# A change to a kernel

A Trainium2 kernel in Tile for eight cores. Each change is traced through the code before it is run; then its result is given, and at the end why.

## The inputs

From the reference program:

~~~python
D_MODEL = 2048
BATCH = 1
SEQ = 256
DEPTH = 1
CHUNK = 64
N_META = 16
D_MIX = D_MODEL
D_POOL = D_MIX // 2
POOL_WINDOWS = (2, 4, 8, 16)
N_POOL_GROUPS = len(POOL_WINDOWS)
POOL_GROUP = D_POOL // N_POOL_GROUPS
D_ATT = D_MIX - D_POOL
HEAD_DIM = 128
N_HEADS = D_ATT // HEAD_DIM
D_IN = D_POOL + 3 * D_ATT + N_HEADS
D_FF = ((8 * D_MODEL // 3 + 255) // 256) * 256
Q_BLOCK = 128
EPS = 1e-6
kernel_name = "hymba_pool_fox_macaron_block"
_drawn_inputs = setup_float32
def setup_float32(seed: int = 0) -> dict:
    key = jax.random.key(0)
    ks = jax.random.split(key, 20)
    f32 = jnp.float32
    def nrm(k, shape, s):
        return jax.random.normal(k, shape, f32) * s
    def gain(k, shape):
        return 1.0 + 0.05 * jax.random.normal(k, shape, f32)
    return {
        "x": jax.random.normal(ks[0], (BATCH, SEQ, D_MODEL), f32),
        "meta_tokens": nrm(ks[1], (N_META, D_MODEL), 1.0),
        "ffn1_norm": gain(ks[2], (DEPTH, D_MODEL)),
        "ffn1_w_gate": nrm(ks[3], (DEPTH, D_MODEL, D_FF), D_MODEL ** -0.5),
        "ffn1_w_up": nrm(ks[4], (DEPTH, D_MODEL, D_FF), D_MODEL ** -0.5),
        "ffn1_w_down": nrm(ks[5], (DEPTH, D_FF, D_MODEL), D_FF ** -0.5),
        "mix_norm": gain(ks[6], (DEPTH, D_MODEL)),
        "w_in": nrm(ks[7], (DEPTH, D_MODEL, D_IN), D_MODEL ** -0.5),
        "b_forget": jax.random.uniform(ks[8], (DEPTH, N_HEADS), f32, minval=1.0, maxval=5.0),
        "q_norm": gain(ks[9], (DEPTH, HEAD_DIM)),
        "k_norm": gain(ks[10], (DEPTH, HEAD_DIM)),
        "pool_w": nrm(ks[11], (DEPTH, N_POOL_GROUPS, POOL_GROUP, POOL_GROUP), POOL_GROUP ** -0.5),
        "pool_scale": 1.0 + 0.1 * jax.random.normal(ks[12], (DEPTH, D_POOL), f32),
        "w_out": nrm(ks[13], (DEPTH, D_MIX, D_MODEL), D_MIX ** -0.5),
        "ffn2_norm": gain(ks[14], (DEPTH, D_MODEL)),
        "ffn2_w_gate": nrm(ks[15], (DEPTH, D_MODEL, D_FF), D_MODEL ** -0.5),
        "ffn2_w_up": nrm(ks[16], (DEPTH, D_MODEL, D_FF), D_MODEL ** -0.5),
        "ffn2_w_down": nrm(ks[17], (DEPTH, D_FF, D_MODEL), D_FF ** -0.5),
    }
def setup_float32(seed=0):
    import zlib
    import numpy as np
    out = dict(_drawn_inputs(seed))
    spreads = {}
    factors = {'q_norm': 6.121, 'k_norm': 6.045, 'ffn2_norm': 3.357}
    for name, (base, spread) in spreads.items():
        noise = np.random.default_rng([zlib.crc32(name.encode()), seed]).standard_normal(out[name].shape)
        drawn = base * np.exp(spread * noise) if base else spread * noise
        out[name] = __import__('jax').numpy.asarray(drawn.astype(out[name].dtype))
    for name, factor in factors.items():
        out[name] = (out[name] * factor).astype(out[name].dtype)
    return out
def setup_inputs():
    return {k: jnp.asarray(v).astype(jnp.bfloat16) for k, v in setup_float32(0).items()}
~~~

## The kernel

This version passes the check below. Parts that the changes do not touch are left out, as marked.

~~~python
import ml_dtypes
import numpy as np
import concourse.bass as bass
import concourse.tile as tile
from concourse import masks, mybir
from concourse.kernels.custom_comms.operand import get_peer_info
from concourse.libnrt import PhysicalAddress, logical_to_physical_core_id
BF = mybir.dt.bfloat16
F32 = mybir.dt.float32
F32R = mybir.dt.float32r
AF = mybir.ActivationFunctionType
OP = mybir.AluOpType
ET = mybir.EngineType
CORES = ("core_a", "core_b", "hbm")
GROUPS = [list(range(8))]
D = 2048
T = 272
NM = 16
S = 256
FF = 704
EPS = 1e-6
BIG = 1e30
KT = 16
HO = (0, 144)
HW = (144, 128)
LN_EXP = "natural_log_exp_and_others"
SILU = "silu_and_others"
def input_shard_spec():
    return {
        "ffn1_w_gate": (None, None, CORES),
        "ffn1_w_up": (None, None, CORES),
        "ffn1_w_down": (None, CORES, None),
        "ffn2_w_gate": (None, None, CORES),
        "ffn2_w_up": (None, None, CORES),
        "ffn2_w_down": (None, None, CORES),
        "w_out": (None, None, CORES),
        "pool_w": (None, ("core_a", "core_b"), None, "hbm"),
        "pool_scale": (None, CORES),
    }
def _tables():
    bf = ml_dtypes.bfloat16
    q = np.arange(128)[:, None]
    k = np.arange(T)[None, :]
    mask = np.zeros((128, 144 + T), np.float32)
    mask[:, 0:144] = np.where(k <= NM + q, 0.0, BIG)[:, 0:144]
    mask[:, 144:] = np.where(k <= 144 + q, 0.0, BIG)
    full = np.zeros((8, T, S), np.float32)
    sel = np.zeros((8, 72, 384), np.float32)
    for core in range(8):
        w = (2, 4, 8, 16)[core // 2]
        for j in range(S):
            t = j + NM
            full[core, t - w + 1 : t + 1, j] += 1.0 / w
            full[core, t, j] -= 1.0
        for r in range(8):
            sel[core, r * 9 + 8, 0:128] = 1.0
            sel[core, r * 9 + core, 128:256] = 1.0
            sel[core, r * 9 + 8, 256:384] = 128.0 * EPS / D
    band = np.zeros((8, 128, 4, 128), np.float32)
    band[:, :, 0] = full[:, 0:128, 0:128]
    band[:, :, 1] = full[:, 128:256, 0:128]
    band[:, :, 2] = full[:, 128:256, 128:256]
    band[:, 0:16, 3] = full[:, 256:272, 128:256]
    return mask.astype(bf), band.astype(bf), sel
def kernel(tc, ins, outs):
    nc = tc.nc
    with tc.manual_schedule(engines={ET.PE, ET.Activation, ET.DVE, ET.SP}):
        _body(tc, nc, ins, outs[0])
def _body(tc, nc, ins, out):
    pe, dve, act, pool, sp = nc.tensor, nc.vector, nc.scalar, nc.gpsimd, nc.sync
    pid = sp.partition_id()
    pidp = pool.partition_id()
    mask, band, sel = _tables()
    d_mask = nc.inline_tensor(mask, name="mask_tab")
    d_band = nc.inline_tensor(band, name="band_tab")
    d_sel = nc.inline_tensor(sel, name="sel_tab")
    SYNC = mybir.DependencyInfo(mybir.DependencyClass.Sync, mybir.DependencyReason.DATA)
    last = []
    small = []
    def wload(o, i, after=None, depth=3, q=None):
        x = (q or sp).dma_start(out=o, in_=i)
        if depth and len(last) >= depth:
            tc.add_manual_dep(x.ins, last[-depth].ins.name, SYNC, reason="pace")
        if after is not None:
            tc.add_manual_dep(x.ins, after.ins.name, SYNC, reason="turn")
        last.append(x)
    def sload(o, i):
        small.append((o, i))
    def sflush(after):
        for o, i in small:
            x = pool.dma_start(out=o, in_=i)
            tc.add_manual_dep(x.ins, after.ins.name, SYNC, reason="turn")
        small.clear()
    with (
        tc.sbuf_pool(name="sb", bufs=1) as sb,
        tc.sbuf_pool(name="wk", bufs=2) as wk,
        tc.psum_pool(name="ps", bufs=6) as ps,
        tc.psum_pool(name="pt", bufs=2) as pt,
    ):
        early = sb.tile([128, 1024 + 4 * T], BF, name="early", tag="late")
        xrow = early[:, 0:1024].rearrange("p (b d) -> p b d", b=2)
        xL = early[:, 1024:].rearrange("p (k t) -> p k t", k=4)
        xmeta = sb.tile([16, 512], BF, name="xmeta", tag="lateh")
        xsl = sb.tile([128, 2, 256], BF, name="xsl")
        xslm = sb.tile([16, 256], BF, name="xslm")
        nrm = sb.tile([16, 128], BF, name="nrm")
        xv = ins["x"][0].rearrange("(b p) d -> p b d", p=128)
        wload(xrow, xv[:, :, 0:512], depth=0, q=act)
        wload(nrm[:], ins["ffn1_norm"][0].rearrange("(k p) -> k p", p=128), depth=0, q=act)
        wload(xmeta[:], ins["meta_tokens"][:, 0:512], depth=0, q=act)
        wload(xsl[:], ins["x"][0, :, bass.ds(pid * 256, 256)].rearrange("(b p) d -> p b d", p=128), depth=0)
        wload(xslm[:], ins["meta_tokens"][:, bass.ds(pid * 256, 256)], depth=0)
        act.preload_act_table_set(LN_EXP)
        hidr = sb.tile([128, 40 * S], BF, name="hidr")
        warm = hidr[:, 0:512]
        dve.memset(warm, 0.0)
        ident = sb.tile([128, 128], BF, name="ident")
        masks.make_identity(nc, ident[:])
        ident = ident[:]
        ones = sb.tile([128, 128], BF, name="ones")
        dve.memset(ones[:], 1.0)
        onesf = sb.tile([128, 128], F32R, name="onesf")
        dve.memset(onesf[:].bitcast(F32), 1.0)
        epst = sb.tile([128, 1], F32, name="epst")
        dve.memset(epst[:], EPS)
        eps2 = sb.tile([128, 1], F32, name="eps2")
        dve.memset(eps2[:], EPS * EPS)
        wf = sb.tile([128, 2, 128], BF, name="wf")
        dve.memset(wf[:], 0.0)
        sq1 = sb.tile([128, 128], BF, name="sq1")
        dve.memset(sq1[:], 0.0)
        dve.memset(sq1[:, 8:9], 1.0)
        pidd = dve.partition_id()
        gu = {}
        def gu_tiles(n):
            gu[n] = [sb.tile([128, 4, 2 * FF], BF, name=f"{n}_gu{c}", tag=f"wgu{c}") for c in range(4)]
            g = ins[n + "_w_gate"][0].rearrange("(k p) f -> p k f", p=128)
            u = ins[n + "_w_up"][0].rearrange("(k p) f -> p k f", p=128)
            return g, u
        g1_, u1_ = gu_tiles("ffn1")
        for kk in (slice(0, 2), slice(2, 4)):
            wload(gu["ffn1"][0][:, kk, 320:FF], g1_[:, kk, 320:FF], depth=0)
            wload(gu["ffn1"][0][:, kk, FF + 320 :], u1_[:, kk, 320:FF], depth=0)
        rows = sb.tile([16, 128], BF, name="rows")
        dve.memset(rows[:], 0.0)
        wd1 = sb.tile([128, 5, D], BF, name="wd1", tag="wd1")
        wd1h = sb.tile([128, 1280], BF, name="wd1h", tag="wd1h")
        def load_rest(turn):
            for c in range(1, 4):
                for kk in (slice(0, 2), slice(2, 4)):
                    kd = slice(c * 4 + kk.start, c * 4 + kk.stop)
                    wload(gu["ffn1"][c][:, kk, 320:FF], g1_[:, kd, 320:FF], turn if c == 1 and kk.start == 0 else None, depth=0)
                    wload(gu["ffn1"][c][:, kk, FF + 320 :], u1_[:, kd, 320:FF], depth=0)
            for c in range(4):
                kd = slice(c * 4, c * 4 + 4)
                wload(gu["ffn1"][c][:, :, FF : FF + 320], u1_[:, kd, 0:320], depth=0)
            for c in range(2):
                kd = slice(c * 4, c * 4 + 4)
                wload(gu["ffn1"][c][:, :, 0:320], g1_[:, kd, 0:320], depth=0)
            sload(wf[:, :, 0:8], ins["w_in"][0, bass.ds(pidp * 256, 256), 4096:4104].rearrange("(m p) f -> p m f", p=128))
            for c in range(2, 4):
                kd = slice(c * 4, c * 4 + 4)
                wload(gu["ffn1"][c][:, :, 0:320], g1_[:, kd, 0:320], depth=0)
            sload(rows[0:2, :], ins["mix_norm"][0, bass.ds(pidp * 256, 256)].rearrange("(m p) -> m p", p=128))
            sload(rows[2:4, :], ins["ffn2_norm"][0, bass.ds(pidp * 256, 256)].rearrange("(m p) -> m p", p=128))
            sload(rows[4:5, :], ins["q_norm"][:, :])
            sload(rows[5:6, :], ins["k_norm"][:, :])
            sload(rows[6:7, :], ins["pool_scale"][:, :])
            wd1v = ins["ffn1_w_down"][0]
            wload(wd1h[0:64, 0:768], wd1v[640:704, 0:768], depth=0)
            wload(wd1h[64:128, 0:768], wd1v[640:704, 768:1536], depth=0)
            wload(wd1h[0:64, 768:1280], wd1v[640:704, 1536:2048], depth=0)
            for j in (3, 4, 0, 1, 2):
                wload(wd1[:, j], wd1v[j * 128 : j * 128 + 128], depth=0)
        def dn_tiles(n, tag):
            return (
                sb.tile([128, 5, 8, 256], BF, name=tag, tag=tag),
                sb.tile([128, 4, 256], BF, name=tag + "h", tag=tag + "h"),
            )
        def load_dn(n, tiles):
            w = ins[n + "_w_down"][0].rearrange("(r f) c -> f r c", r=8)
            for j in (3, 4, 0, 1, 2):
                for r in (slice(0, 4), slice(4, 8)):
                    wload(tiles[0][:, j, r], w[j * 128 : j * 128 + 128, r])
            wload(tiles[1][0:64], w[640:704, 0:4])
            wload(tiles[1][64:128], w[640:704, 4:8])
        bfr = sb.tile([1, 1], BF, name="bfr")
        sload(bfr[:], ins["b_forget"][:, bass.ds(pidp, 1)])
        selt = sb.tile([72, 384], F32R, name="selt")
        sload(selt[:], d_sel[bass.ds(pidp, 1), :, :].rearrange("o p t -> p (o t)"))
        maskt = sb.tile([128, 144 + T], BF, name="maskt")
        sload(maskt[:], d_mask[:, :])
        bandt = sb.tile([128, 4, 128], BF, name="bandt")
        sload(bandt[:], d_band[bass.ds(pidp, 1), :, :, :].rearrange("o p b t -> p (o b) t"))
        def warmup(n):
            for _ in range(n):
                p = ps.tile([128, 512], F32, name="pwarm", tag="acc")
                pe.matmul(p[:], warm[:, 0:128], warm, start=True, stop=True)
        warmup(6)
        gT = sb.tile([128, 16], F32, name="gT")
        p0 = pt.tile([128, 16], BF, name="p0", tag="t")
        pe.transpose(p0[:], nrm[:], ident[0:16, 0:16])
        dve.tensor_copy(gT[:], p0[:])
        xT = sb.tile([128, KT, T], BF, name="xT", tag="xT")
        def pmeta():
            p0 = pt.tile([128, 4, 16], BF, name="pmeta", tag="t")
            for k in range(4):
                pe.transpose(p0[:, k, :], xmeta[:, k * 128 : k * 128 + 128], ident[0:16, 0:16])
            dve.tensor_tensor(xL[:, :, 0:16], p0[:], gT[:, 0:4].unsqueeze(2).to_broadcast([128, 4, 16]), op=OP.mult)
        def trans(k, fill=0):
            ks = slice(k * 128, k * 128 + 128)
            p = pt.tile([128, S], BF, name="ptx", tag="t")
            pe.transpose(p[:, 0:128], xrow[:, 0, ks], ident)
            pe.transpose(p[:, 128:256], xrow[:, 1, ks], ident)
            warmup(fill)
            if k % 2 == 0:
                dve.tensor_scalar(xL[:, k, 16:], p[:], gT[:, k : k + 1], None, op0=OP.mult)
            else:
                act.activation(xL[:, k, 16:], p[:], AF.Copy, scale=gT[:, k : k + 1])
        def gcol(i):
            return 640 if i < 0 else i * 128
        def ucol(i):
            return 768 + i * 128
        colA = [gcol(3), gcol(4), ucol(2), ucol(3), ucol(4)]
        accA = []
        def mm_step(k):
            rhs = xL[:, k, :] if k < 4 else xT[:, k, :]
            for i, col in enumerate(colA):
                pe.matmul(accA[i][:], gu["ffn1"][k // 4][:, k % 4, col : col + 128], rhs, start=k == 0, stop=k == KT - 1)
        h0T = sb.tile([128, 2, T], BF, name="h0T")
        hgs = sb.tile([128, 2, T], BF, name="hgs")
        sqs = sb.tile([128, 2, T], BF, name="sqs")
        gown = sb.tile([128, 2], F32, name="gown")
        stx = sb.tile([8, T], F32R, name="stx")
        dve.tensor_copy(gown[:], gT[:, bass.ds(pidd * 2, 2)])
        rb1 = sb.tile([128, T], F32, name="rb1")
        with tc.collective(replica_groups=GROUPS, shared_outs=[xT[:], stx[:]], sems=3) as cx:
            po = ps.tile([128, 2, T], BF, name="pown", tag="acc")
            def own():
                for m in range(2):
                    ms = slice(m * 128, m * 128 + 128)
                    pe.transpose(po[:, m, 0:16], xslm[:, ms], ident[0:16, 0:16])
                    pe.transpose(po[:, m, 16:144], xsl[:, 0, ms], ident)
                    pe.transpose(po[:, m, 144:272], xsl[:, 1, ms], ident)
                dve.tensor_scalar(hgs[:, 0, :], po[:, 0], gown[:, 0:1], None, op0=OP.mult)
                tg = act.activation(hgs[:, 1, :], po[:, 1], AF.Copy, scale=gown[:, 1:2])
                for m in range(2):
                    dst = xT[:].rearrange("p (r m) t -> p m r t", m=2)[:, m]
                    inc = cx.remote_dma_broadcast_einops(dst, hgs[:, m, :], remote_sem=cx.sems[m], repeat="R p f -> S p R f")
                    cx.wait_inc(cx.sems[m], inc, acquire=[dst])
                return tg
            def own_stat():
                dve.tensor_copy(h0T[:], po[:])
                act.activation(sqs[:], h0T[:], AF.Square)
                p = pt.tile([128, T], F32, name="pstx", tag="t")
                for m in range(2):
                    pe.matmul(p[:], ones[:], sqs[:, m, :], start=m == 0, stop=m == 1)
                sts = wk.tile([1, T], F32R, name="stsx", tag="stsx", bufs=1)
                stsx = act.copy(sts[:], p[0:1, :])
                inc = cx.remote_dma_broadcast_einops(stx[:], sts[:], remote_sem=cx.sems[2], repeat="R p f -> S (R p) f")
                cx.wait_inc(cx.sems[2], inc, acquire=[stx[:]])
                return stsx
            turn = own()
            load_rest(turn)
            trans(0, 1)
            trans(1)
            pmeta()
            accA += [ps.tile([128, T], F32, name=f"accA{i}", tag="acc") for i in range(5)]
            mm_step(0)
            trans(2)
            mm_step(1)
            trans(3)
            turn = own_stat()
            sflush(turn)
            mm_step(2)
            mm_step(3)
            for k in range(4, 13):
                mm_step(k)
            prb = pt.tile([128, T], F32, name="prb", tag="t")
            pe.matmul(prb[:], onesf[0:8, :], stx[:], start=True, stop=True)
            act.activation(rb1[:], prb[:], AF.Ln, scale=1.0 / D, bias=epst[:, 0:1])
            act.activation(rb1[:], rb1[:], AF.Exp, scale=-0.5)
            act.preload_act_table_set(SILU)
            for k in range(13, 16):
                mm_step(k)
        lo, hi = slice(0, 64), slice(64, 128)
        def proj(n, col, rhs, W, ks=range(KT), p=None):
            if p is None:
                p = ps.tile([128, W], F32, name="pgu", tag="acc")
            for k in ks:
                pe.matmul(p[:], gu[n][k // 4][:, k % 4, col : col + 128], rhs(k), start=k == ks_first, stop=k == ks_last)
            return p
        ks_first, ks_last = 0, KT - 1
        def sw(cc, dst, src, sem):
            inc = cc.remote_dma_broadcast_einops(dst, src, remote_sem=sem, repeat="R p f -> S p R f")
            cc.wait_inc(sem, inc, acquire=[dst])
            return cc.last_trigger
        def ranks(arm):
            rank, node = arm.logical % 8, arm.node_id_4
            return rank, lambda r: PhysicalAddress.from_phys(logical_to_physical_core_id(arm.logical - rank + r, node), node_id=node)
        def gather0(cc, parts):
            for arm in tc.SwitchCoreId([ET.Pool], n=128):
                rank, core = ranks(arm)
                to = core(0)
                masks_ = [get_peer_info(core(r), to).peer_dma_mask for r in range(8)]
                for dst, sem in parts:
                    if rank:
                        cc.remote_dma(dst[:, rank], dst[:, 0], remote_sem=sem, pid=to.pnc, routing_id=to.rid, dma_engine_mask=masks_[rank])
                    else:
                        cc.wait_inc(sem, sum(m.bit_count() for m in masks_[1:]), acquire=[dst[:, 1:8]])
        hid = hidr[:].rearrange("p (j r t) -> p j r t", j=5, r=8)
        def xchg(side, h, m):
            o = side * 4352 + (m * 1152 if h == 0 else 2304 + m * 1024)
            return hidr[:, o : o + 8 * HW[h]].rearrange("p (r t) -> p r t", r=8)
        hgA = sb.tile([128, 2, 8, 144], BF, name="hgA")
        hgB = sb.tile([128, 2, 8, 128], BF, name="hgB")
        hgh = (hgA, hgB)
        stA = sb.tile([72, 144], F32R, name="stA")
        stB = sb.tile([72, 128], F32R, name="stB")
        sth = (stA, stB)
        class Glu:
            def __init__(self, cc, rb, W, off, sems, nm):
                self.cc, self.rb, self.W, self.off, self.sems, self.nm = cc, rb, W, off, sems, nm
                self.g = {}
                self.u = {}
                self.inc = 0
            def _u(self, i):
                if i not in self.u:
                    self.u[i] = wk.tile([128, self.W], BF, name=f"u{self.nm}", tag="u", bufs=7)
                return self.u[i]
            def gate(self, i, p):
                self.g[i] = wk.tile([128, self.W], BF, name=f"g{self.nm}", tag="g", bufs=4)
                dve.tensor_tensor(self.g[i][:], p[:], self.rb[:], op=OP.mult)
            def up(self, i, p):
                dve.tensor_tensor(self._u(i)[hi], p[lo], self.rb[lo], op=OP.mult)
                dve.tensor_tensor(self._u(i + 1)[lo], p[hi], self.rb[hi], op=OP.mult)
            def mixed(self, p):
                self.g[5] = wk.tile([128, self.W], BF, name=f"gh{self.nm}", tag="gh", bufs=2)
                dve.tensor_tensor(self.g[5][lo], p[lo], self.rb[lo], op=OP.mult)
                dve.tensor_tensor(self._u(0)[lo], p[hi], self.rb[hi], op=OP.mult)
            def make(self, i, o):
                n_ = 128 if i < 5 else 64
                s1 = wk.tile([128, self.W], BF, name="s1", tag="s1")
                act.activation(s1[0:n_], self.g[i][0:n_], AF.Silu)
                dve.tensor_tensor(o[0:n_], s1[0:n_], self.u[i][0:n_], op=OP.mult)
            def send(self, i):
                n_ = 128 if i < 5 else 64
                hm = wk.tile([128, self.W], BF, name="hm", tag="hm", bufs=3)
                self.make(i, hm)
                cs = slice(self.off, self.off + self.W)
                dst = hid[:, i, :, cs] if i < 5 else hidh[0:64, :, cs]
                self.inc += self.cc.remote_dma_broadcast_einops(dst, hm[0:n_], remote_sem=self.sems, repeat="R p f -> S p R f")
            def arrive(self):
                cs = slice(self.off, self.off + self.W)
                self.cc.wait_inc(self.sems, self.inc, acquire=[hid[:, :, :, cs], hidh[0:64, :, cs]])
                dve.tensor_copy(hidh[hi, 0:4, cs], hidh[lo, 4:8, cs])
        hgain = sb.tile([128, 2, T], F32, name="hgain")
        h1T = sb.tile([128, 2, T], F32, name="h1T")
        gc = sb.tile([128, 16], F32, name="gc")
        gqk = sb.tile([128, 1], F32, name="gqk")
        bcol = sb.tile([128, 1], F32, name="bcol")
        nbcol = sb.tile([128, 1], F32, name="nbcol")
        wi = sb.tile([128, 4, KT, 128], BF, name="wi", tag="late")
        wid = ins["w_in"][0].rearrange("(r m p) f -> p m r f", m=2, p=128)
        hm1 = sb.tile([128, 6, T], BF, name="hm1")
        fin = sb.tile([128, 2, 8, 256], BF, name="fin", tag="fj")
        st2 = sb.tile([128, 2, 128], F32R, name="st2")
        vpA = sb.tile([128, 256], BF, name="vpA")
        vpB = sb.tile([128, 128], BF, name="vpB")
        pairx = sb.tile([128, 2, 384], BF, name="pairx")
        pbA = sb.tile([128, 256], BF, name="pbA")
        pbB = sb.tile([128, T], BF, name="pbB")
        ones16 = sb.tile([128, 128], BF, name="ones16")
        for t in (fin, st2, vpA, pbA, pairx, ones16):
            z = pool.memset(t[:].bitcast(F32) if t is st2 else t[:], 0.0)
            tc.add_manual_dep(z.ins, turn.ins.name, SYNC, reason="turn")
        pool.memset(ones16[0:16, :], 1.0)
        pida = act.partition_id()
        with tc.collective(replica_groups=GROUPS, shared_outs=[hidr[:], hgA[:], hgB[:], stA[:], stB[:], wi[:]], sems=16) as cc:
            sems = cc.sems
            x1 = lambda k: xT[:, k, :]
            G = Glu(cc, rb1, T, 0, None, "1")
# ... lines 383 to 402 left out
            wl = [sb.tile([128, 2, 8, 256], BF, name=f"wl{b}", tag=f"wgu{b}") for b in range(2)]
            wst = sb.tile([128, 4, 8, 128], BF, name="wst", tag="wgu2")
            for c in range(4):
                src = wid[:, bass.ds(pid % 2, 1), :, bass.ds((pid // 2) * 256 + wcol[c], 256)]
                wload(wl[c // 2][:, c % 2], src.rearrange("p o r f -> p (o r) f"))
            def wi_stage(c):
                dve.tensor_copy(wst[:, c], wl[c // 2][:, c % 2, :, bass.ds(128 - (pidd % 2) * 128, 128)])
            def wi_own(c, copy, me):
                copy(wi[:, c, bass.ds((me % 2) * 8, 8), :], wl[c // 2][:, c % 2, :, bass.ds((me % 2) * 128, 128)])
            def wi_swap(b):
                total = set()
                for arm in tc.SwitchCoreId([ET.Pool], n=128):
# ... lines 415 to 417 left out
                    for c in (2 * b, 2 * b + 1):
                        o = (rank % 2) * 8
                        cc.remote_dma(
                            wi[:, c, o : o + 8, :], wst[:, c], remote_sem=sems[12 + b], local_sem=sems[14 + b],
                            pid=to.pnc, routing_id=to.rid, dma_engine_mask=mask,
                        )
                    total.add((2 * get_peer_info(to, core(rank)).peer_dma_mask.bit_count(), 2 * mask.bit_count()))
# ... lines 425 to 428 left out
            p = pt.tile([128, 16], BF, name="pgc", tag="t")
            pe.transpose(p[:], rows[:], ident[0:16, 0:16])
            dve.tensor_copy(gc[:], p[:])
            ghalf = sb.tile([128, 2], F32, name="ghalf")
# ... lines 433 to 436 left out
            p = pt.tile([128, 1], F32, name="pb", tag="t")
            pe.matmul(p[:], ones[0:1, :], bfr[0:1, 0:1], start=True, stop=True)
            dve.tensor_copy(bcol[:], p[:])
            dve.tensor_scalar(nbcol[:], p[:], -1.0, None, op0=OP.mult)
            def down1(h, m, at=0, mid=None):
                W = HW[h]
                cs = slice(HO[h], HO[h] + W)
                nb = 3
                banks = [ps.tile([128, nb, W], F32, name=f"pd{h}{m}", tag="acc") for _ in range(0, 8, nb)]
                snd = xchg(0, h, m)
                full = (3, 4, 0, 1, 2)
                def one(d, j):
                    o = banks[d // nb][:, d % nb, :]
                    col = slice(d * 256 + m * 128, d * 256 + m * 128 + 128)
                    final = d % nb == nb - 1 or d == 7
                    if j < 5:
                        pe.matmul(o, wd1[:, j, col], hm1[:, j, cs], start=False, stop=final and j == full[-1])
                    else:
                        side = hi if d // 3 == 1 else lo
                        c0 = (d % 3 + 3 * (d // 6)) * 256 + m * 128
                        pe.matmul(o, wd1h[side, c0 : c0 + 128], hm1[side, 5, cs], start=firsts[d // nb], stop=False)
                        firsts[d // nb] = False
                def evac(b):
                    lo_, hi_ = b * nb, min(8, b * nb + nb)
                    src = banks[b][:, 0 : hi_ - lo_, :]
                    if b == 1 or (b == 2 and h == 1):
                        return act.copy(snd[:, lo_:hi_], src)
                    return dve.tensor_copy(snd[:, lo_:hi_], src)
# ... lines 465 to 487 left out
            def sum1(h, m, on_pe):
                rcv = xchg(1, h, m)
                if on_pe:
                    p = pt.tile([128, HW[h]], F32, name="psum1", tag="t")
                    for r in range(8):
                        pe.matmul(p[:], ident, rcv[:, r, :], start=r == 0, stop=r == 7)
                else:
                    p = wk.tile([128, HW[h]], F32, name="dsum1", tag="dsum", bufs=1)
                    dve.tensor_reduce(p[:], rcv.rearrange("p r t -> p t r"), axis=mybir.AxisListType.X, op=OP.add)
                return fin1(h, m, p)
            def fin1(h, m, p):
                cs = slice(HO[h], HO[h] + HW[h])
                dve.scalar_tensor_tensor(hgs[:, m, cs], p[:], ghalf[:, m : m + 1], hgain[:, m, cs], op0=OP.mult, op1=OP.add)
                sw(cc, hgh[h][:, m], hgs[:, m, cs], sems[6 + 3 * h + m])
                dve.scalar_tensor_tensor(h1T[:, m, cs], p[:], 0.5, h0T[:, m, cs], op0=OP.mult, op1=OP.add)
                act.activation(sqs[:, m, cs], h1T[:, m, cs], AF.Square)
                if (h, m) != (1, 0):
                    gain2(h, m)
            def gain2(h, m):
                cs = slice(HO[h], HO[h] + HW[h])
                dve.tensor_scalar(hgain[:, m, cs], h1T[:, m, cs], gc[:, 2 + m : 3 + m], None, op0=OP.mult)
            def stat1(h):
                cs = slice(HO[h], HO[h] + HW[h])
                p = pt.tile([128, HW[h]], F32, name="pst", tag="t")
                for m in range(2):
                    pe.matmul(p[:], wf[:, m, :], hgs[:, m, cs], start=m == 0, stop=False)
                for m in range(2):
                    pe.matmul(p[:], sq1[:], sqs[:, m, cs], start=False, stop=m == 1)
                sts = wk.tile([9, HW[h]], F32R, name="sts", tag="sts")
                act.copy(sts[:], p[0:9, :])
                inc = cc.remote_dma_broadcast_einops(sth[h][:], sts[:], remote_sem=sems[8 + 3 * h], repeat="R p f -> S (R p) f")
                cc.wait_inc(sems[8 + 3 * h], inc, acquire=[sth[h][:]])
                return cc.last_trigger
            pw = sb.tile([128, 2, 128], BF, name="pw")
            wo = sb.tile([128, KT, 256], BF, name="wo", tag="wo")
            wov = ins["w_out"][0].rearrange("(k p) c -> p k c", p=128)
            wi_stage(0)
            down1(0, 0)
# ... lines 526 to 529 left out
            for c in range(2):
                wload(wo[:, c * 4 : c * 4 + 4], wov[:, c * 4 : c * 4 + 4], None if c else tg01, 2)
            wi_own(2, act.copy, pida)
            wi_swap(0)
# ... lines 534 to 537 left out
            def mid10(tg):
                wload(wo[:, 8:12], wov[:, 8:12], tg, 2)
                sum1(0, 1, False)
            down1(1, 0, 0, mid10)
            down1(1, 1, 2, lambda _: stat1(0))
            g2_, u2_ = gu_tiles("ffn2")
            def load_gu2(grp, idx, depth, after=None):
                for i in idx:
                    c, h = i // 4, i // 2 % 2
                    if grp == 0:
                        col, src, part = ((320, g2_, 320), (FF + 320, u2_, 320))[i % 2]
                        n_ = FF - 320
                    else:
                        c, h = i % 8 // 2, i % 2
                        col, src, part = ((FF, u2_, 0), (0, g2_, 0))[i // 8]
                        n_ = 320
                    kd = slice(c * 4 + h * 2, c * 4 + h * 2 + 2)
                    wload(gu["ffn2"][c][:, h * 2 : h * 2 + 2, col : col + n_], src[:, kd, part : part + n_], after, depth)
                    after = None
            zz = {}
            rb2 = sb.tile([128, T], F32, name="rb2")
            kn = sb.tile([128, T], F32R, name="kn")
            cum = sb.tile([128, T], F32, name="cum")
            vp = sb.tile([128, 3, 128], BF, name="vp")
            ex = sb.tile([128, 64, 128], BF, name="ex", tag="wd1")
# ... lines 563 to 565 left out
            def win(h, m, cs):
                for c in cs:
                    key = (h, 0) if c < 2 else (h, 1) if c == 2 else "p"
                    if key not in zz:
                        zz[key] = ps.tile([128, 2, HW[h]] if c < 2 else [128, HW[h] if c == 2 else T], F32, name=f"pz{h}{c}", tag="acc")
                    p = zz[key][:, c, :] if c < 2 else zz[key][:] if c == 2 else zz[key][:, HO[h] : HO[h] + HW[h]]
                    for r in range(8):
                        mm = pe.matmul(
                            p, wi[:, c, 8 * m + r, :], hgh[h][:, m, r, :],
                            start=m == 0 and r == 0 and (c in (0, 2) or c == 3 and h == 0),
                            stop=m == 1 and r == 7 and (c in (1, 2) or c == 3 and h == 1),
                        )
                return mm
            def stats(h):
                W = HW[h]
                p = pt.tile([128, 2, W], F32, name="psel", tag="t")
                pe.matmul(p[:, 0, :], selt[:, 0:128], sth[h][:], start=True, stop=True)
                pe.matmul(p[:, 1, :], selt[:, 128:256], sth[h][:], start=True, stop=True)
                rb = rb2[:, HO[h] : HO[h] + W]
                act.activation(rb, p[:, 0, :], AF.Ln, scale=1.0 / D, bias=epst[:, 0:1])
                act.activation(rb, rb, AF.Exp, scale=-0.5)
                return p
            def flog(h, p):
                W = HW[h]
                fl = wk.tile([128, W], F32, name="fl", tag="fl", bufs=1)
                dve.tensor_tensor(fl[:], p[:, 1, :], rb2[:, HO[h] : HO[h] + W], op=OP.mult)
                return fl
            def forget(h, fl):
                W = HW[h]
                cs = slice(HO[h], HO[h] + W)
                fa = wk.tile([128, W], F32, name="fa", tag="fa", bufs=1)
                mn = wk.tile([128, W], F32, name="mn", tag="mn", bufs=1)
                first = dve.tensor_scalar(mn[:], fl[:], bcol[:, 0:1], 0.0, op0=OP.add, op1=OP.min)
                dve.scalar_tensor_tensor(fa[:], mn[:], 2.0, fl[:], op0=OP.mult, op1=OP.subtract)
                return mn, fa, first
            def forget1(fa):
                act.activation(fa[:], fa[:], AF.Exp, bias=nbcol[:, 0:1])
                act.activation(fa[:], fa[:], AF.Ln, bias=1.0)
            def forget2(h, mn, fa):
                W = HW[h]
                cs = slice(HO[h], HO[h] + W)
                init = 0.0 if h == 0 else cum[:, 143:144]
                dve.tensor_tensor_scan(cum[:, cs], mn[:], fa[:], init, op0=OP.add, op1=OP.subtract)
            def norm1(h):
                zs = wk.tile([128, 2, HW[h]], BF, name="zs", tag="zs")
                act.activation(zs[:], zz[h, 0][:], AF.Square)
                return zs
            def norm2(h, zs):
                W = HW[h]
                p = ps.tile([128, 2, W], F32, name="pn", tag="acc")
                pe.matmul(p[:], selt[:, 256:384], sth[h][:].unsqueeze(1).to_broadcast([72, 2, W]), start=True, stop=False)
                pe.matmul(p[:], ones[:], zs[:], start=False, stop=True)
                rr = wk.tile([128, 2, W], F32, name="rr", tag="rr", bufs=1)
                ln = act.activation(rr[:], p[:], AF.Ln, scale=1.0 / 128, bias=eps2[:, 0:1])
                act.activation(rr[:], rr[:], AF.Exp, scale=-0.5)
                return rr, ln
            def norm3(h, rr):
                W = HW[h]
                cs = slice(HO[h], HO[h] + W)
                q0 = W - 128
                qn = sb.tile([128, 128], F32R, name=f"qn{h}")
                dve.scalar_tensor_tensor(qn[:], zz[h, 0][:, 0, q0:], gqk[:, 0:1], rr[:, 0, q0:], op0=OP.mult, op1=OP.mult)
                dve.tensor_tensor(kn[:, cs], zz[h, 0][:, 1, :], rr[:, 1, :], op=OP.mult)
                return qn
            def vp1(h):
                W = HW[h]
                t = (vpA, vpB)[h]
                dve.tensor_tensor(t[:, 0:W], zz[h, 1][:], rb2[:, HO[h] : HO[h] + W], op=OP.mult)
            def vp2(h):
                p = pt.tile([128, 2, 128], BF, name="pvt", tag="t")
                if h == 0:
                    pe.transpose(p[:, 0, :], vpA[:, 0:128], ident)
                    pe.transpose(p[:, 1, :], vpA[:, 128:256], ident)
                    dve.tensor_copy(vp[:, 0:2], p[:])
                else:
                    pe.transpose(p[:, 0, :], vpB[:], ident)
                    dve.tensor_copy(vp[:, 2], p[:, 0])
            def pool_send():
                po = sb.tile([128, T], BF, name="pooled")
                tg = dve.tensor_tensor(po[:], zz["p"][:], rb2[:], op=OP.mult)
                total = set()
                for arm in tc.SwitchCoreId([ET.Pool], n=128):
                    rank, core = ranks(arm)
                    for r in (rank, rank ^ 1):
                        to, m = core(r), get_peer_info(core(rank), core(r)).peer_dma_mask
                        cc2.remote_dma(pairx[:, rank % 2, 0:T], po[:], remote_sem=s3[4], local_sem=s3[5], pid=to.pnc, routing_id=to.rid, dma_engine_mask=m)
                    total.add(sum(get_peer_info(core(r), core(rank)).peer_dma_mask.bit_count() for r in (rank, rank ^ 1)))
                assert len(total) == 1
                total = total.pop()
                cc2.wait_inc(s3[4], total, acquire=[pairx[:, :, 0:T]])
                cc2.wait_inc(s3[5], total, acquire_for_writing=[po[:]])
                return tg
            def score(h, qn):
                nk = 144 if h == 0 else T
                p = ps.tile([128, nk], F32, name="pscore", tag="acc")
                pe.matmul(p[:], ident, maskt[:, 0:144] if h == 0 else maskt[:, 144:], start=True, stop=False)
                pe.matmul(p[:], qn[:], kn[:, 0:nk], start=False, stop=True)
                sc = wk.tile([128, T], F32, name="sc", tag="sc", bufs=1)
                mx = wk.tile([128, 1], F32, name="mx", tag="mx")
                dve.tensor_tensor_reduce(sc[:, 0:nk], p[:], cum[:, 0:nk], 1.0, 3e38, op0=OP.add, op1=OP.min, accum_out=mx[:])
                pb_ = (pbA, pbB)[h]
                act.activation(pb_[:, 0:nk], sc[:, 0:nk], AF.Exp, bias=mx[:, 0:1], scale=-1.0)
                return pb_
            def probT(h, pb_):
                p = pt.tile([128, 3, 128], BF, name="ppt", tag="t")
                t = wk.tile([128, 3, 128], BF, name="prT", tag="prT")
                pe.transpose(p[:, 0, :], pb_[:, 0:128], ident)
                if h == 1:
                    pe.transpose(p[:, 1, :], pb_[:, 144:272], ident)
                pe.transpose(p[:, 2, :], pb_[:, 128:256], ident)
                n = slice(0, 3, 2 - h)
                dve.tensor_copy(t[:, n], p[:, n])
                return t
            def attend(h, t):
                p = ps.tile([128, 128], F32, name="po", tag="acc")
                q = pt.tile([128, 128], F32, name="prow", tag="t")
                for i in (1, 0):
                    o = q[:] if i else p[:]
                    l = lambda b: vp[:, b, :] if i == 0 else (ones16 if b == 1 else ones)[:]
                    pe.matmul(o, l(0), t[:, 0], start=True, stop=False)
                    if h == 1:
                        pe.matmul(o, l(2), t[:, 1], start=False, stop=False)
                    pe.matmul(o, l(1), t[:, 2], start=False, stop=True)
                rs = wk.tile([128, 128], F32, name="rs", tag="z", bufs=1)
                act.activation(rs[:], q[:], AF.Ln)
                act.activation(rs[:], rs[:], AF.Exp, scale=-1.0)
                return p, rs
            def attend2(h, p, rs):
                at = wk.tile([128, 128], BF, name="att", tag="att")
                tg = dve.tensor_tensor(at[:], p[:], rs[:], op=OP.mult)
                sw(cc2, mixa[:, h], at[:], s2[1 + h])
                return tg
            mm0 = win(0, 0, (0,))
            for cs in (slice(12, 14), slice(14, 16)):
                wload(wo[:, cs], wov[:, cs], mm0, 3)
            load_gu2(0, (0,), 3)
            win(0, 0, (1, 2, 3))
            win(0, 1, (0,))
            psA = stats(0)
            sum1(1, 0, False)
            flA = flog(0, psA)
            sum1(1, 1, True)
            win(0, 1, (1,))
            zsA = norm1(0)
            win(0, 1, (3,))
            stat1(1)
            rrA, _ = norm2(0, zsA)
            mfA = forget(0, flA)
            forget1(mfA[1])
            gain2(1, 0)
            win(1, 0, (3, 0))
            small.append((pw[:], ins["pool_w"][0, 0].rearrange("(m p) c -> p m c", p=128)))
            sflush(mfA[2])
            load_gu2(0, range(1, 6), 4, mfA[2])
        hidh = sb.tile([128, 8, S], BF, name="hidh", tag="wd1h")
        with tc.collective(replica_groups=GROUPS, shared_outs=[ex[:], pairx[:, :, 0:T], st2[0:8], hidr[:], hidh[0:64], fin[:]], sems=19) as cc2:
            s2, s3, cc3 = cc2.sems[0:10], cc2.sems[10:19], cc2
            h2T = sb.tile([128, 2, S], F32R, name="h2T")
            h2s = sb.tile([128, 2, S], BF, name="h2s")
            sq2 = sb.tile([128, 2, S], BF, name="sq2")
            ph = {}
            rb3 = {}
            def mix1():
                p = pt.tile([128, 3, 128], F32, name="pmx", tag="t")
                for b in range(3):
                    for m in range(2):
                        pe.matmul(p[:, b, :], pairx[:, m, b * 128 : b * 128 + 128], pw[:, m, :], start=b == 0 and m == 0, stop=b == 2 and m == 1)
                mt = sb.tile([128, 3, 128], BF, name="mixt")
                dve.tensor_copy(mt[:, 0:2], p[:, 0:2])
                return mt, p
            def mix2(mt, q):
                p = pt.tile([128, 2, 128], F32, name="pbd", tag="t")
                dve.tensor_copy(mt[:, 2], q[:, 2])
                for i in range(4):
                    pe.matmul(p[:, i // 2, :], mt[:, (i + 1) // 2, :], bandt[:, i], start=i == 0, stop=i == 3)
                return p
            def mix3(h, p):
                mx = sb.tile([128, 128], BF, name=f"mixo{h}")
                if h:
                    act.activation(mx[:], p[:, h], AF.Copy, scale=gc[:, 6:7])
                else:
                    dve.tensor_scalar(mx[:], p[:, h], gc[:, 6:7], None, op0=OP.mult)
                sw(cc2, mixp[:, h], mx[:], s2[9 if h else 0])
            def wout(h, m, part):
                first = (h, m) not in ph
                if first:
                    ph[h, m] = ps.tile([128, 128], F32, name=f"ph{h}{m}", tag="acc")
                p = ph[h, m]
                for k in range(8):
                    src = (mixa if part else mixp)[:, h, k, :]
                    pe.matmul(p[:], wo[:, part * 8 + k, m * 128 : m * 128 + 128], src, start=first and k == 0, stop=not first and k == 7)
            def fin2(h, m):
                cs = slice(h * 128, h * 128 + 128)
                c1 = slice(NM + h * 128, NM + h * 128 + 128)
                dve.scalar_tensor_tensor(h2s[:, m, cs], ph[h, m][:], gc[:, 2 + m : 3 + m], hgain[:, m, c1], op0=OP.mult, op1=OP.add)
                sw(cc2, h2g[:, h, m], h2s[:, m, cs], s2[3 + 3 * h + m])
                dve.tensor_tensor(h2T[:, m, cs], ph[h, m][:], h1T[:, m, c1], op=OP.add)
                act.activation(sq2[:, m, cs], h2T[:, m, cs], AF.Square)
            def stat2(h):
                cs = slice(h * 128, h * 128 + 128)
                p = pt.tile([128, 128], F32, name="pst2", tag="t")
                for m in range(2):
                    pe.matmul(p[:], ones[:], sq2[:, m, cs], start=m == 0, stop=m == 1)
                sts = wk.tile([1, 128], F32R, name="sts2", tag="sts2")
                act.copy(sts[:], p[0:1, :])
                inc = cc2.remote_dma_broadcast_einops(st2[0:8, h], sts[:], remote_sem=s2[5 + 3 * h], repeat="R p f -> S (R p) f")
                cc2.wait_inc(s2[5 + 3 * h], inc, acquire=[st2[0:8, h]])
            def rstd3(h):
                rb = sb.tile([128, 128], F32, name=f"rb3{h}")
                p = pt.tile([128, 128], F32, name="prs2", tag="t")
                pe.matmul(p[:], onesf[:], st2[:, h], start=True, stop=True)
                act.activation(rb[:], p[:], AF.Ln, scale=1.0 / D, bias=epst[:, 0:1])
                act.activation(rb[:], rb[:], AF.Exp, scale=-0.5)
                rb3[h] = rb
            order = list(range(0, KT, 2)) + list(range(1, KT, 2))
            ks_first, ks_last = order[0], order[-1]
            cols2 = (("u", 2), ("g", 3), ("u", 3), ("g", 4), ("u", 4))
            acc2 = {}
            def ffn2a(h, part):
                if h not in acc2:
                    b0 = ps.tile([128, 4, 128], F32, name="pgu", tag="acc")
                    b1 = ps.tile([128, 128], F32, name="pgu", tag="acc")
                    acc2[h] = [b0[:, i, :] for i in range(4)] + [b1[:]]
                for k in part:
                    for i, (kind, t) in enumerate(cols2):
                        col = gcol(t) if kind == "g" else ucol(t)
                        pe.matmul(
                            acc2[h][i], gu["ffn2"][k // 4][:, k % 4, col : col + 128], h2g[:, h, k % 2, k // 2, :],
                            start=k == order[0] and i in (0, 4), stop=k == order[-1] and i in (3, 4),
                        )
            GL = {}
            def ffn2b(h):
                GL[h] = G = Glu(cc3, rb3[h], 128, h * 128, s3[h], "2")
                for p, (kind, i) in zip(acc2[h], cols2):
                    (G.gate if kind == "g" else G.up)(i, p)
                    if kind == "u" and i > 2:
                        G.send(i)
            def keep(n):
                p = ps.tile([128, 128], F32, name="pkeep", tag="acc")
                for _ in range(n):
                    pe.matmul(p[:], ones[:], ident, start=True, stop=True)
            qA = norm3(0, rrA)
            forget2(0, *mfA[0:2])
            win(1, 1, (3,))
            psB = stats(1)
# ... lines 811 to 866 left out
            identf = sb.tile([128, 128], F32R, name="identf")
            dve.tensor_copy(identf[:], ident)
            h2n = sb.tile([128, 2, 256], F32, name="h2n")
            def resid(h):
                p = pt.tile([128, 256], F32R, name="ph2", tag="t")
                for m in range(2):
                    pe.transpose(p[:, m * 128 : m * 128 + 128], h2T[:, m, h * 128 : h * 128 + 128], identf[:])
                act.copy(h2n[:, h, :], p[:])
# ... lines 875 to 880 left out
            for h in range(2):
                xs = lambda k: h2g[:, h, k % 2, k // 2, :]
                G = GL[h]
# ... lines 884 to 894 left out
            def down2(h, cols, p):
                bs = slice(h * 128, h * 128 + 128)
                for j in (3, 4, 0, 1, 2, 5):
                    for r in range(8 if j < 5 else 4):
                        if j < 5:
                            pe.matmul(p[:], hid[:, j, r, bs], wd2[0][:, j, r, cols], start=j == 3 and r == 0, stop=False)
                        else:
                            pe.matmul(p[:], hidh[:, r, bs], wd2[1][:, r, cols], start=False, stop=r == 3)
            def store(parts):
                gather0(cc3, [(fin[:, h, :, cols], sem) for h, cols, sem in parts])
                for h, cols, sem in parts:
                    od = out[0, h * 128 : h * 128 + 128, :].rearrange("p (r f) -> p r f", r=8)
                    sp.dma_start(out=od[:, :, cols], in_=fin[:, h, :, cols])
            parts = []
            for i, (h, c0, n_) in enumerate(((0, 0, 256), (1, 0, 64), (1, 64, 64), (1, 128, 64), (1, 192, 64))):
                cols = slice(c0, c0 + n_)
                p = ps.tile([128, n_], F32, name="pd2", tag="acc")
# ... lines 912 to 918 left out
~~~

## The check

Each version is built for the chip and then run in the instruction-level simulator with its race detector on. The run must end, and the outputs must be finite and agree with the reference within bounds. A version can fail by a data race, a semaphore race, a deadlock, NaN or inf, wrong values, a read of memory that it has not written, or a refusal by the build. The simulator fills memory that was never written with NaN and refuses most reads of bytes that still belong to an earlier tile. Tile gives a tile its slot at its first write; tiles of one tag take their slots in the order in which the code first writes them, while other ready work may be reordered; a deadlock over slots is found when the kernel is built. The race detector takes semaphore waits and drains, with what follows from them, as order. Queue order serves between TensorE's matmuls and transposes, except in the row-tile case below; on another engine it does not order a compute instruction's write after an earlier compute instruction's read, whatever the distance. It also counts as data races, when nothing orders them, two engines on one PSUM bank and 32-partition quadrant, reads included; two matmuls from different row tiles of one tiling mode into one bank and quadrant; and two Pool instructions in which different Q7 cores both read or both write the same 16 partitions, the cores being counted from each operand's start partition. A wait on an engine's compute instruction covers its earlier compute instructions. Most reads of SBUF or PSUM bytes last written under another tensor's name are refused, padding included.

## Change 1, to the kernel above

~~~diff
--- before.py
+++ after.py
@@ -69,7 +69,6 @@
 def _body(tc, nc, ins, out):
     pe, dve, act, pool, sp = nc.tensor, nc.vector, nc.scalar, nc.gpsimd, nc.sync
     pid = sp.partition_id()
-    pidp = pool.partition_id()
     mask, band, sel = _tables()
     d_mask = nc.inline_tensor(mask, name="mask_tab")
     d_band = nc.inline_tensor(band, name="band_tab")
@@ -86,10 +85,9 @@
         last.append(x)
     def sload(o, i):
         small.append((o, i))
-    def sflush(after):
+    def sflush():
         for o, i in small:
-            x = pool.dma_start(out=o, in_=i)
-            tc.add_manual_dep(x.ins, after.ins.name, SYNC, reason="turn")
+            wload(o, i, depth=0)
         small.clear()
     with (
         tc.sbuf_pool(name="sb", bufs=1) as sb,
@@ -145,6 +143,20 @@
         dve.memset(rows[:], 0.0)
         wd1 = sb.tile([128, 5, D], BF, name="wd1", tag="wd1")
         wd1h = sb.tile([128, 1280], BF, name="wd1h", tag="wd1h")
+        bfr = sb.tile([1, 1], BF, name="bfr")
+        sload(bfr[:], ins["b_forget"][:, bass.ds(pid, 1)])
+        selt = sb.tile([72, 384], F32R, name="selt")
+        sload(selt[:].bitcast(F32), d_sel[bass.ds(pid, 1), :, :].rearrange("o p t -> p (o t)"))
+        maskt = sb.tile([128, 144 + T], BF, name="maskt")
+        sload(maskt[:], d_mask[:, :])
+        bandt = sb.tile([128, 4, 128], BF, name="bandt")
+        sload(bandt[:], d_band[bass.ds(pid, 1), :, :, :].rearrange("o p b t -> p (o b) t"))
+        sload(wf[:, :, 0:8], ins["w_in"][0, bass.ds(pid * 256, 256), 4096:4104].rearrange("(m p) f -> p m f", p=128))
+        sload(rows[0:2, :], ins["mix_norm"][0, bass.ds(pid * 256, 256)].rearrange("(m p) -> m p", p=128))
+        sload(rows[2:4, :], ins["ffn2_norm"][0, bass.ds(pid * 256, 256)].rearrange("(m p) -> m p", p=128))
+        sload(rows[4:5, :], ins["q_norm"][:, :])
+        sload(rows[5:6, :], ins["k_norm"][:, :])
+        sload(rows[6:7, :], ins["pool_scale"][:, :])
         def load_rest(turn):
             for c in range(1, 4):
                 for kk in (slice(0, 2), slice(2, 4)):
@@ -157,15 +169,10 @@
             for c in range(2):
                 kd = slice(c * 4, c * 4 + 4)
                 wload(gu["ffn1"][c][:, :, 0:320], g1_[:, kd, 0:320], depth=0)
-            sload(wf[:, :, 0:8], ins["w_in"][0, bass.ds(pidp * 256, 256), 4096:4104].rearrange("(m p) f -> p m f", p=128))
+            sflush()
             for c in range(2, 4):
                 kd = slice(c * 4, c * 4 + 4)
                 wload(gu["ffn1"][c][:, :, 0:320], g1_[:, kd, 0:320], depth=0)
-            sload(rows[0:2, :], ins["mix_norm"][0, bass.ds(pidp * 256, 256)].rearrange("(m p) -> m p", p=128))
-            sload(rows[2:4, :], ins["ffn2_norm"][0, bass.ds(pidp * 256, 256)].rearrange("(m p) -> m p", p=128))
-            sload(rows[4:5, :], ins["q_norm"][:, :])
-            sload(rows[5:6, :], ins["k_norm"][:, :])
-            sload(rows[6:7, :], ins["pool_scale"][:, :])
             wd1v = ins["ffn1_w_down"][0]
             wload(wd1h[0:64, 0:768], wd1v[640:704, 0:768], depth=0)
             wload(wd1h[64:128, 0:768], wd1v[640:704, 768:1536], depth=0)
@@ -184,14 +191,6 @@
                     wload(tiles[0][:, j, r], w[j * 128 : j * 128 + 128, r])
             wload(tiles[1][0:64], w[640:704, 0:4])
             wload(tiles[1][64:128], w[640:704, 4:8])
-        bfr = sb.tile([1, 1], BF, name="bfr")
-        sload(bfr[:], ins["b_forget"][:, bass.ds(pidp, 1)])
-        selt = sb.tile([72, 384], F32R, name="selt")
-        sload(selt[:], d_sel[bass.ds(pidp, 1), :, :].rearrange("o p t -> p (o t)"))
-        maskt = sb.tile([128, 144 + T], BF, name="maskt")
-        sload(maskt[:], d_mask[:, :])
-        bandt = sb.tile([128, 4, 128], BF, name="bandt")
-        sload(bandt[:], d_band[bass.ds(pidp, 1), :, :, :].rearrange("o p b t -> p (o b) t"))
         def warmup(n):
             for _ in range(n):
                 p = ps.tile([128, 512], F32, name="pwarm", tag="acc")
@@ -271,7 +270,6 @@
             mm_step(1)
             trans(3)
             turn = own_stat()
-            sflush(turn)
             mm_step(2)
             mm_step(3)
             for k in range(4, 13):
@@ -715,7 +713,7 @@
             gain2(1, 0)
             win(1, 0, (3, 0))
             small.append((pw[:], ins["pool_w"][0, 0].rearrange("(m p) c -> p m c", p=128)))
-            sflush(mfA[2])
+            sflush()
             load_gu2(0, range(1, 6), 4, mfA[2])
         hidh = sb.tile([128, 8, S], BF, name="hidh", tag="wd1h")
         with tc.collective(replica_groups=GROUPS, shared_outs=[ex[:], pairx[:, :, 0:T], st2[0:8], hidr[:], hidh[0:64], fin[:]], sems=19) as cc2:
~~~

### Trace

1. The hunks in order.
- `pidp = pool.partition_id()` goes.
- `sflush` loses its argument. It now calls `wload(o, i, depth=0)`, so the copies are issued from SP and not from Pool, with no manual edge.
- The tiles `bfr`, `selt`, `maskt`, `bandt` and all `sload` calls move ahead of `load_rest`. Offsets use `pid`, and the destination of `selt` becomes `selt[:].bitcast(F32)`.
- Inside `load_rest`, the first `sload` becomes `sflush()`, and the five `rows` entries go.
- The old tile block goes.
- `sflush(turn)` after `own_stat` goes.
- `sflush(mfA[2])` for `pw` becomes `sflush()`.
No PSUM tile, pool tag, shape or collective semaphore count changes.

2. Names at the new place. The moved block uses `wf`, `rows`, `d_sel`, `d_mask`, `d_band`, `T` and `pid`. `wf` is made before `sq1`, and `rows` is made just above `wd1`. The three tables are made at the top, and `pid = sp.partition_id()` stays. The printed lines hold no other use of `pidp`. The lines left out cannot be checked for it, and nothing is inferred from them.

3. Engine of the offset. A register value belongs to one engine. Every moved offset now uses `pid`, taken on SP, and `wload` issues from `(q or sp)` with `q=None`, so SP issues. The two match. For core 7, `bass.ds(pid * 256, 256)` gives 1792 to 2047, inside the 2048 rows. `bass.ds(pid, 1)` gives 7 of 8 in `d_sel`, `d_band` and `b_forget`.

4. Are the transfers legal on HWDGE? The Trainium skill, on DMA, says that a cast during DMA is SWDGE only and that a float32r destination always casts. Dtypes one by one:
- `bfr`: bf16 from bf16.
- `maskt` and `bandt`: BF from tables made with `.astype(bf)`.
- `wf` and `rows`: bf16 from bf16 inputs.
- `pw`: bf16 from bf16.
- `selt`: the table is np.float32 and the tile is F32R. The destination is viewed as F32, so both sides are float32 and nothing is cast.
The one transfer that needed SWDGE has been turned into a plain copy.

5. What does the F32R matmul then read? `pe.matmul(p[:, 0, :], selt[:, 0:128], sth[h][:], ...)` reads 4-byte words of the same tensor that the DMA wrote through a view, so the name is unchanged. Would the builder ask for a writer with F32R output? `dve.memset(onesf[:].bitcast(F32), 1.0)` followed by `pe.matmul(prb[:], onesf[0:8, :], stx[:], ...)` shows one F32-viewed writer feeding an F32R operand. That writer is a memset and not a DMA, so the case is near but not identical. The Trainium skill does not state such a demand, and a small risk stays here.

6. Values in `selt`: 0, 1.0 and 128·1e-6/2048 = 6.25e-8. Zero and 1.0 have no low mantissa bits to lose. The third is the epsilon term of `norm2`. Left unrounded, it differs by a tiny relative amount from a rounded one, which is invisible against bf16 data.

7. Shapes and descriptors.
- `selt`: [72, 384] from "o p t -> p (o t)" with o = 1, so 72 rows of 1536 bytes.
- `bandt`: [128, 4, 128] viewed on the DRAM side as p (o b) t, which matches.
- `wf[:, :, 0:8]`: 128 × 2 runs of 16 bytes, so 256 descriptors.
- `rows[0:2]`: two runs of 256 bytes. `bfr` is one element.
All are far below 65,535 per engine. Dim 0 carries the partition in every SBUF pattern, and no later dim steps partitions.

8. Order against the memsets. `dve.memset(wf[:], 0.0)` and `dve.memset(rows[:], 0.0)` are traced before `sflush()`, because `load_rest(turn)` runs after `own()`. Each DMA overwrites bytes that VectorE wrote, so a write-after-write edge is tracked and becomes a semaphore wait on SP. The five `rows` DMAs cover partitions 0:2, 2:4, 4, 5 and 6, which are disjoint, so having no order between them is harmless.

9. Does the removed `after` edge carry a needed order? It was `own_stat`'s `act.copy` for the small loads. None of the twelve destinations is touched by `own_stat`, which uses `po`, `h0T`, `sqs`, `pstx`, `sts`, `ones` and `stx`. The first readers of the small tiles (`pe.transpose(p[:], rows[:], ...)`, the `bfr` matmul, `stat1` with `wf`, `stats` with `selt`, `score` with `maskt`, `mix2` with `bandt`) are all traced after the new `sflush()`. Each gets a tracked wait on its DMA, so no read precedes its write in the trace.

10. The queue of pending items. By the first `sflush()`, `small` holds bfr, selt, maskt, bandt, wf, two two-row entries and three one-row entries, ten in all. Correction to step 9, which said twelve destinations: there are ten entries, over six tiles. `small.clear()` empties the list. Later only `pw` is appended, so the second flush issues one copy.

11. Pacing through `last`. `wload` appends each copy, and `last` grows by ten inside `load_rest`. More plain loads follow (two for gu, three for `wd1h`, five for `wd1`), all with depth 0. The first printed paced load afterwards is the `wl` loop at depth 3: for c = 0, `last[-3]` is a `wd1` load unless unseen lines add others, and either way it lies earlier on the same SP stream. For the second flush, `pw` goes in after `load_gu2(0, (0,), 3)`. The next call has depth 4, so its first load waits for `last[-4]`: `pw`, the gu load and the two `wo` loads are the last four, giving the first of the `wo` pair. All of these are issued earlier, so no edge points forward.

12. Can SP now block what it must feed? SP is in `manual_schedule`, so its loads keep trace order. The small loads sit behind the wait on `turn`, the ACT copy in `own()`. That copy needs `xsl`, `xslm` and `gown`, loaded before by SP and ACT. Nothing in `own()` reads a small tile.
`pw` sits behind the `wgu0` load of ffn2. That load waits for the readers of `wl0`, `wi_stage` and `wi_own` for c = 0 and 1. Their calls belong to the `down1` region, partly left out, and that wait existed before. `pw` itself is first read in `mix1`, in the `cc2` block. The gu load does not depend on `mix1`, so no cycle forms.

13. Does losing `mfA[2]` matter for `pw`? The tile has its own tag, `pw = sb.tile([128, 2, 128], BF, name="pw")`, so no earlier tenant has to leave. The load may run early and harms nothing. `load_gu2(0, range(1, 6), 4, mfA[2])` keeps its own edge.

14. Space. The same tiles with the same tags in `sb` are only made earlier, so growth is zero.

15. Forecast: no race, cycle or unwritten read follows from the printed lines. The riskiest new access is the HWDGE write to `selt[:].bitcast(F32)` read by F32R matmuls. The no-cast count in step 4 closes it, with the `onesf` view as nearest support. What remains is a possible builder refusal over the F32-viewed DMA writer. A pass is expected.

Verdict before the run: it passes the check (chance of passing: 85 in 100).

### Result

The version passed the check.

## Why change 1 passed

A near version was refused by the build:

~~~text
ValueError: only gpsimd can initiate dmas that cast (dtypes that differ, or float32r to float32r), but attempted to cast in_=AP(tensor=DRamTensorHandle(name='sel_tab', shape=VecI64([8, 72, 384]), dtype=dt.float32, base_partition=0, manual_sbuf_range=None, manual_base_name=None, donated_from=None), offset=RuntimeValue(val=BinaryOp(left=RuntimeValue(val=RegisterHandle(name="SP_tmp_partition_id_96", engine=SP), min_val=0, max_val=7, guaranteed_mod_val=0, out_of_modulus=1), right=RuntimeValue(val=27648, min_val=27648, max_val=27648, guaranteed_mod_val=0, out_of_modulus=27648), op=mult), min_val=0, max_val=193536, guaranteed_mod_val=0, out_of_modulus=27648), ap=[[384, 72], [1, 384]], const_val=No [cut]
~~~

From that version to this one:

~~~diff
--- before.py
+++ after.py
@@ -147,5 +147,5 @@
         sload(bfr[:], ins["b_forget"][:, bass.ds(pid, 1)])
         selt = sb.tile([72, 384], F32R, name="selt")
-        sload(selt[:], d_sel[bass.ds(pid, 1), :, :].rearrange("o p t -> p (o t)"))
+        sload(selt[:].bitcast(F32), d_sel[bass.ds(pid, 1), :, :].rearrange("o p t -> p (o t)"))
         maskt = sb.tile([128, 144 + T], BF, name="maskt")
         sload(maskt[:], d_mask[:, :])
~~~

The change takes the small loads from Pool and puts them on SP: `sflush` now calls `wload(o, i, depth=0)`, and `wload` issues from `(q or sp)`. Only Pool's software path may cast during a DMA. The Trainium skill on DMA adds that a float32r source is read as float32, so a float32r destination always casts. `selt` is an F32R tile filled from `sel_tab`, which is float32. On Pool the old `sload(selt[:], ...)` was legal.

On SP the same destination is refused, and the near version did exactly that. Its message names `sel_tab`, `dtype=dt.float32` and an offset register with `engine=SP`, and says that only gpsimd can start a casting DMA. The two versions differ in one line: `sload(selt[:].bitcast(F32), ...)`. With that view both sides are float32, so it is a plain copy.

The other queued sources match their tiles: bf16 inputs, and `mask.astype(bf)` and `band.astype(bf)` into BF tiles. The offsets moved with the engine, from `pidp` to `pid`. The removed `after` edges only timed the loads. No small destination is touched by `own_stat`. The memsets of `wf` and `rows` are traced before the flush and the readers after it, so Tile supplies those waits.

On a chip. No chip run of this version is shown, and a pass in the simulator leaves that open.

The trace in hindsight. The forecast was right, and step 4 decided it through the cast rule and the float32 view. Step 9's "twelve destinations" is false: there are ten entries over six tiles, as step 10 corrects. Step 12's "xsl, xslm and gown, loaded before by SP and ACT" is false for `gown`: `dve.tensor_copy(gown[:], gT[...])` makes it on VectorE from `gT`. No cycle comes of it. Step 5 left open whether the builder wants an F32R writer for an F32R matmul operand; the pass settles that for this DMA view. Steps 2, 11 and 12 touch left-out lines (other uses of `pidp`, loads before `wl`, `down1`); the pass shows no fault there.

To carry over. When a DMA moves from Pool to SP, compare the dtypes of both sides, counting a float32r destination as a cast even from float32, and check that runtime offsets come from the new engine's register.
